# A change to a kernel

A Trainium2 kernel in Tile. Each change is traced through the code before it is run; then its result is given, and at the end why.

## The inputs

From the reference program:

~~~python
D_MODEL = 1024
BATCH = 1
SEQ = 1024
DEPTH = 1
N_META = 16
D_MIX = D_MODEL
EPS = 1e-6
DIFF_HEADS = 4
DIFF_QK_DIM = 64
DIFF_V_DIM = 2 * DIFF_QK_DIM
DIFF_WIDTH = DIFF_HEADS * DIFF_V_DIM
ATTN_BLOCK = 128
REL_BUCKETS = 32
REL_MAX_DIST = 128
HGRN_HEADS = 4
HGRN_EXPAND = 128
HGRN_WIDTH = D_MIX - DIFF_WIDTH
HGRN_HEAD_V = HGRN_WIDTH // HGRN_HEADS
HGRN_KDIM = HGRN_HEADS * HGRN_EXPAND
HGRN_CHUNK = 16
COL_SIZES = [DIFF_HEADS * 2 * DIFF_QK_DIM,
             DIFF_HEADS * 2 * DIFF_QK_DIM,
             DIFF_WIDTH,
             HGRN_KDIM,
             HGRN_KDIM,
             HGRN_WIDTH,
             HGRN_WIDTH]
IN_COLS = sum(COL_SIZES)
SPLITS = [int(s) for s in np.cumsum(COL_SIZES)[:-1]]
D_FF = 2816
CONV_WIDTH = 3
kernel_name = "hymba_diffattn_hgrn2_convffn_layer"
_drawn_inputs = setup_inputs
def setup_inputs(seed: int = 0) -> dict:
    key = jax.random.key(seed)
    ks = jax.random.split(key, 17)
    f32 = jnp.float32
    def nrm(k, shape, s):
        return jax.random.normal(k, shape, f32) * s
    def gain(k, shape):
        return 1.0 + 0.02 * jax.random.normal(k, shape, f32)
    return {
        "x": nrm(ks[0], (BATCH, SEQ, D_MODEL), 1.0),
        "meta_tokens": nrm(ks[1], (N_META, D_MODEL), 1.0),
        "rel_bias_table": nrm(ks[2], (REL_BUCKETS, DIFF_HEADS), 0.5),
        "hgrn_lb_logits": nrm(ks[3], (DEPTH + 1, HGRN_KDIM), 0.1),
        "ln_mix_pre": gain(ks[4], (DEPTH, D_MODEL)),
        "ln_mix_post": gain(ks[5], (DEPTH, D_MODEL)),
        "w_in": nrm(ks[6], (DEPTH, D_MODEL, IN_COLS), D_MODEL ** -0.5),
        "diff_lambda": nrm(ks[7], (DEPTH, 4, DIFF_QK_DIM), 0.1),
        "diff_subln": gain(ks[8], (DEPTH, DIFF_V_DIM)),
        "hgrn_gnorm": gain(ks[9], (DEPTH, HGRN_HEAD_V)),
        "w_out": nrm(ks[10], (DEPTH, D_MIX, D_MODEL), D_MIX ** -0.5),
        "ln_ffn_pre": gain(ks[11], (DEPTH, D_MODEL)),
        "ln_ffn_post": gain(ks[12], (DEPTH, D_MODEL)),
        "w_ffn_up": nrm(ks[13], (DEPTH, D_MODEL, 2 * D_FF), D_MODEL ** -0.5),
        "ffn_conv_w": nrm(ks[14], (DEPTH, CONV_WIDTH, 2 * D_FF), CONV_WIDTH ** -0.5),
        "ffn_conv_b": nrm(ks[15], (DEPTH, 2 * D_FF), 0.01),
        "w_ffn_down": nrm(ks[16], (DEPTH, D_FF, D_MODEL), D_FF ** -0.5),
    }
def setup_inputs(seed=0):
    import zlib
    import numpy as np
    out = dict(_drawn_inputs(seed))
    spreads = {}
    factors = {'ln_mix_post': 3.299,
     'diff_subln': 4.154,
     'hgrn_gnorm': 5.17,
     'ln_ffn_pre': 3.39,
     'ln_ffn_post': 4.999,
     'ffn_conv_b': 6.939}
    for name, (base, spread) in spreads.items():
        noise = np.random.default_rng([zlib.crc32(name.encode()), seed]).standard_normal(out[name].shape)
        drawn = base * np.exp(spread * noise) if base else spread * noise
        out[name] = __import__('jax').numpy.asarray(drawn.astype(out[name].dtype))
    for name, factor in factors.items():
        out[name] = (out[name] * factor).astype(out[name].dtype)
    return out
~~~

## The kernel

This version passes the check below. Parts that the changes do not touch are left out, as marked.

~~~python
import math
from contextlib import ExitStack
import concourse.bass as bass
import concourse.tile as tile
from concourse import mybir
from concourse._compat import with_exitstack
from concourse.masks import make_identity
F32 = mybir.dt.float32
F32R = mybir.dt.float32r
I32 = mybir.dt.int32
AF = mybir.ActivationFunctionType
ALU = mybir.AluOpType
AX = mybir.AxisListType
PSUM = bass.MemoryType.PSUM
P = 128
META = 16
SEQ = 1024
L = META + SEQ
D = 1024
KD = D // P
DFF = 2816
NF = DFF // P
HEADS = 4
NBLK = 9
EPS = 1e-6
BIG = 9.0e18
NEG = -3.0e38
GROUPS = [(0, 3), (3, 6), (6, 9)]
WIN = [(0, 342), (342, 342), (684, 340)]
AT = SEQ + 2
KORD = [4, 5, 6, 7, 0, 1, 2, 3]
def start(i):
    return 0 if i == 0 else META + P * (i - 1)
def rows(i):
    return META if i == 0 else P
def interleave(dense, sides, fill):
    sides = list(sides)
    live = True
    def feed(budget):
        nonlocal live
        while live and budget > 0:
            c = next(dense, False)
            if c is False:
                live = False
            elif c is None:
                return
            else:
                budget -= c
    while sides:
        for s in list(sides):
            if next(s, False) is False:
                sides.remove(s)
            feed(fill)
    feed(1e12)
@with_exitstack
def layer_kernel(ctx: ExitStack, tc: tile.TileContext, x, meta, table, lbl, gpre, gpost, win,
                 lamv, subln, gnorm, wout, gfpre, gfpost, wup, cw, cb, wdown, onehot, masks, out):
    nc = tc.nc
    V, A, G, T, SY = nc.vector, nc.scalar, nc.gpsimd, nc.tensor, nc.sync
    dump = globals().get("_DUMP")
    def pool(name, bufs, side="left", space=None):
        kw = {"side": side} if space is None else {"space": space}
        cm = tc.tile_pool(name=name, bufs=bufs, reuse_waits="tile", **kw)
        return cm, cm.__enter__()
    def close(*cms):
        for cm in cms:
            cm.__exit__(None, None, None)
    A.preload_act_table_set("natural_log_exp_and_others")
    ctx.enter_context(tc.manual_schedule(engines={mybir.EngineType.PE}))
    c_cm, cp = pool("const", 1)
    w_cm, wp = pool("weights", 1, "right")
    d_cm, dp = pool("scratch", 1, space=bass.MemoryType.DRAM)
    p_cm, pp = pool("ps", 2, space=PSUM)
    def const(shape, name, dt=F32):
        return cp.tile(shape, dt, tag=name, name=name)
# ... lines 76 to 91 left out
    hsc = dp.tile([SEQ, D], F32, tag="hsc", name="hsc")
    rsc = dp.tile([HEADS, P * 384], F32, tag="rsc", name="rsc")
    def ps_in(name):
        return pp.tile([P, 512], F32, tag="ip", name=name)
    def ps_m(name):
        return pp.tile([P, 512], F32, tag="m", name=name)
    def ps_s(name):
        return pp.tile([P, 2, 512], F32, tag="S", name=name)
    def split(hi, lo, raw, eng=None):
        A.copy(hi, raw)
        (eng or G).tensor_tensor(lo, raw, hi.bitcast(F32), op=ALU.subtract)
    def load_split(src, name, where=None, bufs=4):
        raw = wp.tile([P, 512], F32, tag="wr", name=f"wr_{name}", bufs=3)
        hi = (where or wp).tile([P, 512], F32R, tag="wh", name=f"wh_{name}", bufs=bufs)
        lo = (where or wp).tile([P, 512], F32R, tag="wl", name=f"wl_{name}", bufs=bufs)
        SY.dma_start(raw, src)
        split(hi, lo, raw)
        return hi, lo
    def rstd_of(dst, ss, n):
        A.activation(dst, ss, AF.Ln, bias=eps[: dst.shape[0]], scale=1.0 / n)
        A.activation(dst, dst, AF.Exp, scale=-0.5)
    mx_cm, mxp = pool("mix", 1)
    mixT = mxp.tile([P, 8, L], F32, tag="mixT", name="mixT")
    at_cm, atp = pool("at", 1)
    ahi = atp.tile([P, KD, L], F32R, tag="ahi", name="ahi")
    alo = atp.tile([P, KD, L], F32R, tag="alo", name="alo")
    h_cm, hp = pool("hgrn", 1, "right")
    z_cm, zp = pool("pre", 2, "right")
    def load_m(m, name, where=None, bufs=4):
        return [load_split(win[m][:, 512 * c: 512 * (c + 1)], f"{name}_{c}", where, bufs) for c in range(2)]
    def proj_group(g, parts, name, evac):
        b0, b1 = GROUPS[g]
        t0, t1 = start(b0), start(b1 - 1) + P
        n = t1 - t0
        pt = ps_in(f"pi_{name}_{g}")
        cost = max(115.0, 0.42 * n)
        for k in range(KD):
            hi, lo = parts[k // 4]
            s = slice(P * (k % 4), P * (k % 4 + 1))
            T.matmul(pt[:, :n], hi[:, s], ahi[:, k, t0:t1], start=(k == 0), stop=False)
            yield cost
            T.matmul(pt[:, :n], hi[:, s], alo[:, k, t0:t1], start=False, stop=False)
            yield cost
            T.matmul(pt[:, :n], lo[:, s], ahi[:, k, t0:t1], start=False, stop=(k == KD - 1))
            if k == KD - 1:
                evac(g, b0, b1, t0, t1, pt[:, :n])
            yield cost
    gb = zp.tile([P, D], F32, tag="gb", name="gb", bufs=1)
    first = {}
    def pre_block(i):
        r = rows(i)
        xt = zp.tile([P, D], F32, tag="xt", name=f"xt{i}", bufs=3)
        SY.dma_start(xt[:r], meta if i == 0 else x[P * (i - 1): P * i, :])
        if i == 0:
            SY.dma_start(gb, gpre.to_broadcast([P, D]))
        xs = zp.tile([P, D], F32, tag="xs", name=f"xs{i}")
        ss = zp.tile([P, 1], F32, tag="ss", name=f"ss{i}")
        A.activation(xs[:r], xt[:r], AF.Square, accum_out=ss[:r])
        rstd_of(ss[:r], ss[:r], D)
        V.scalar_tensor_tensor(xs[:r], xt[:r], ss[:r], gb[:r], ALU.mult, ALU.mult)
        for half in range(2):
            pt = ps_m(f"px{i}_{half}")
            for j in range(4):
                k = 4 * half + j
                T.transpose(pt[:, j * r:(j + 1) * r], xs[:r, P * k: P * (k + 1)], ident[:r, :r])
            pv = pt[:, : 4 * r].rearrange("p (k t) -> p k t", k=4)
            s = slice(start(i), start(i) + r)
            ks = slice(4 * half, 4 * half + 4)
            A.copy(ahi[:, ks, s], pv)
            V.tensor_tensor(alo[:, ks, s], pv, ahi[:, ks, s].bitcast(F32), op=ALU.subtract)
            yield
    def smalls():
        SY.dma_start(mask, masks)
        lg = zp.tile([P, 2, HEADS], F32, tag="lg", name="lg", bufs=1)
        SY.dma_start(lg, lbl)
        SY.dma_start(sub8, subln)
        V.tensor_scalar(sub8, sub8, 0.8, None, ALU.mult)
        SY.dma_start(gn, gnorm)
        SY.dma_start(cwt, cw)
        SY.dma_start(cbt, cb)
        lmx = zp.tile([P, HEADS], F32, tag="lmx", name="lmx", bufs=1)
        V.tensor_tensor(lmx, lg[:, 0], lg[:, 1], op=ALU.max)
        for l in range(2):
            V.tensor_tensor(lg[:, l], lg[:, l], lmx, op=ALU.subtract)
        A.activation(lg, lg, AF.Exp)
        V.tensor_tensor(lmx, lg[:, 0], lg[:, 1], op=ALU.add)
        V.reciprocal(lmx, lmx)
        V.tensor_tensor(lb, lg[:, 0], lmx, op=ALU.mult)
        V.tensor_scalar(omlb, lb, -1.0, 1.0, ALU.mult, ALU.add)
    def bias_tables():
        lv = zp.tile([P, 4, 64], F32, tag="lv", name="lv", bufs=1)
        SY.dma_start(lv, lamv.to_broadcast([P, 256]))
        le = zp.tile([P, 2], F32, tag="le", name="le", bufs=1)
        for l in range(2):
            V.tensor_tensor(lv[:, 2 * l], lv[:, 2 * l], lv[:, 2 * l + 1], op=ALU.mult)
            V.reduce_sum(le[:, l:l + 1], lv[:, 2 * l], axis=AX.X)
        A.activation(le, le, AF.Exp)
        V.tensor_tensor(nlam, le[:, 1:2], le[:, 0:1], op=ALU.subtract)
        V.tensor_scalar(nlam, nlam, -(0.8 - 0.6 * math.exp(0.0)), None, ALU.add)
        oh = zp.tile([32, 384], F32, tag="oh", name="oh", bufs=1)
        SY.dma_start(oh, onehot)
        tb = zp.tile([32, HEADS], F32, tag="tb", name="tb", bufs=1)
        SY.dma_start(tb, table)
        tbb = zp.tile([32, HEADS, P], F32, tag="tbb", name="tbb", bufs=1)
        V.tensor_copy(tbb, tb.rearrange("b (h o) -> b h o", o=1).to_broadcast([32, HEADS, P]))
        for h in range(HEADS):
            pt = ps_m(f"pb{h}")
            T.matmul(pt[:, :384], tbb[:, h], oh, start=True, stop=True)
            rb = zp.tile([P, 384], F32, tag="rb", name=f"rb{h}", bufs=1)
            V.tensor_copy(rb, pt[:, :384])
            V.tensor_scalar(rb[:, :256], rb[:, :256], rb[:, 0:1], None, ALU.subtract)
            G.memset(rb[:, 256:], NEG)
            SY.dma_start(rsc[h].rearrange("(p c) -> p c", p=P), rb)
            yield
    def to_nat(dst, srcT, b0, b1, name):
        pt = ps_m(f"pn_{name}")
        j0 = b0
        if b0 == 0:
            T.transpose(pt[:META, 256:384], srcT[:, :META], ident)
            A.copy(dst[:META, 0], pt[:META, 256:384])
            j0 = 1
        off = start(j0) - start(b0)
        n = b1 - j0
        for j in range(n):
            T.transpose(pt[:, P * j: P * (j + 1)], srcT[:, off + P * j: off + P * (j + 1)], ident)
        A.copy(dst[:, j0:b1], pt[:, : P * n].rearrange("p (j c) -> p j c", c=P))
    def sigmoid(dst, e, src):
        A.activation(e, src, AF.Exp, scale=-1.0)
        V.tensor_scalar(e, e, BIG, None, ALU.min)
        A.activation(e, e, AF.Ln, bias=one)
        A.activation(dst, e, AF.Exp, scale=-1.0)
    late = []
    def hgrn_in(h):
        t = {
            "f": hp.tile([P, L], F32, tag="f", name=f"f{h}"),
            "kr": hp.tile([P, L], F32, tag="kr", name=f"kr{h}"),
            "vn": hp.tile([P, NBLK, P], F32, tag="vn", name=f"vn{h}"),
            "qf": mixT[:, 4 + h],
            "gate": mixT[:, h],
            "h": h,
        }
        def sg(nm):
            return hp.tile([P, 384], F32, tag="sg", name=f"sg_{nm}", bufs=2)
        def ev_f(g, b0, b1, t0, t1, pt):
            fs = t["f"][:, t0:t1]
            sigmoid(fs, sg(f"f{h}_{g}")[:, : t1 - t0], pt)
            V.tensor_scalar(fs, fs, omlb[:, h:h + 1], lb[:, h:h + 1], ALU.mult, ALU.add)
            V.tensor_scalar(t["kr"][:, t0:t1], fs, -1.0, 1.0, ALU.mult, ALU.add)
        def ev_q(g, b0, b1, t0, t1, pt):
            A.mul(t["qf"][:, t0:t1], pt, 128 ** -0.5)
        def ev_i(g, b0, b1, t0, t1, pt):
            ht = hp.tile([P, 384], F32, tag="ht", name=f"ht{h}_{g}", bufs=3)
            V.tensor_copy(ht[:, : t1 - t0], pt)
            late.append((t["vn"], ht, b0, b1, f"vh{h}_{g}"))
        def ev_g(g, b0, b1, t0, t1, pt):
            s = sg(f"g{h}_{g}")[:, : t1 - t0]
            V.tensor_copy(t["gate"][:, t0:t1], pt)
            sigmoid(s, s, pt)
            V.tensor_tensor(t["gate"][:, t0:t1], t["gate"][:, t0:t1], s, op=ALU.mult)
        return t, [(16 + h, f"hf{h}", ev_f), (12 + h, f"hq{h}", ev_q), (20 + h, f"hi{h}", ev_i), (24 + h, f"hg{h}", ev_g)]
    def flush():
        while late:
            to_nat(*late.pop(0))
    def hgrn_unit(t, u, sh):
        h = t["h"]
        f, kr, vn, qf, gate = t["f"], t["kr"], t["vn"], t["qf"], t["gate"]
        b0, b1 = [(0, 1), (1, 3), (3, 6), (6, 9)][u]
        n = b1 - b0
        C = rows(b0)
        t0, t1 = start(b0), start(b0) + n * C
        N = n * C
        levels = int(math.log2(C))
        krv, qfv = kr[:, t0:t1], qf[:, t0:t1]
        nm = f"{h}_{u}"
        am = hp.tile([P, 3, P], F32, tag="am", name=f"am{nm}", bufs=2)
# ... lines 267 to 274 left out
        tt = hp.tile([P, 384], F32, tag="tt", name=f"tt{nm}", bufs=2)
# ... lines 276 to 300 left out
        kn = hp.tile([P, 3, P], F32, tag="ht", name=f"kn{nm}", bufs=3)
# ... lines 302 to 309 left out
        for c in range(nn):
            T.matmul(pu[:, c * P:(c + 1) * P], kn[:C, c], vn[:C, b0 + c], start=True, stop=True)
        states = [sh["state"]]
        for c in range(nn):
            ns = hp.tile([P, P], F32, tag="st", name=f"st{nm}_{c}", bufs=5)
            if states[-1] is None:
                V.tensor_copy(ns, pu[:, c * P:(c + 1) * P])
            else:
                V.scalar_tensor_tensor(ns, states[-1], prev[:, c:c + 1], pu[:, c * P:(c + 1) * P], ALU.mult, ALU.add)
            states.append(ns)
        sh["state"] = states[nn]
        sh["done"] = u + 1
        yield 1
        po = ps_s(f"po{nm}")[:, 0]
        for c in range(n):
            cs = slice(c * C, (c + 1) * C)
            T.matmul(po[:, cs], vn[:C, b0 + c], am[:C, c, :C], start=True, stop=(states[c] is None))
            if states[c] is not None:
                T.matmul(po[:, cs], states[c], qfv[:, cs], start=False, stop=True)
        yield from normed(mixT[:, 4 + h, t0:t1], po[:, :N], N, gn, nm, gate[:, t0:t1])
    def normed(dst, src, N, gain, nm, gate=None):
        sq = hp.tile([P, 384], F32, tag="sq", name=f"sq{nm}", bufs=1)
        A.activation(sq[:, :N], src, AF.Square)
        yield 1
        pss = ps_m(f"ss{nm}")
        T.matmul(pss[:, :N], ones, sq[:, :N], start=True, stop=True)
        rs = hp.tile([P, 384], F32, tag="rs", name=f"rs{nm}", bufs=1)
        rstd_of(rs[:, :N], pss[:, :N], 128.0)
        V.scalar_tensor_tensor(dst, src, gain, rs[:, :N], ALU.mult, ALU.mult)
        if gate is not None:
            V.tensor_tensor(dst, dst, gate, op=ALU.mult)
        yield 1
    def hgrn_workers(t):
        sh = {"done": 0, "state": None}
        def work(us):
            for u in us:
                yield from hgrn_unit(t, u, sh)
        return [work([0, 2]), work([1, 3])]
    def attn_in(h):
        qs = [ap_.tile([P, L], F32R, tag=f"q{m}", name=f"q{m}_{h}") for m in range(2)]
        ks = [ap_.tile([P, L], F32R, tag=f"k{m}", name=f"k{m}_{h}") for m in range(2)]
        kl = ap_.tile([P, L], F32R, tag="kl", name=f"kl{h}")
        vn = ap_.tile([P, NBLK, P], F32, tag="avn", name=f"avn{h}")
        rr = ap_.tile([P, 256], F32, tag="rr", name=f"rr{h}")
        SY.dma_start(rr, rsc[h][127:127 + P * 383].rearrange("(p c) -> p c", c=383)[:, :256])
        own = [slice(0, 64), slice(64, 128)]
        oth = [slice(64, 128), slice(0, 64)]
        def ev_q(g, b0, b1, t0, t1, pt):
            for m in range(2):
                A.mul(qs[m][own[m], t0:t1], pt[own[m]], 0.125)
                V.scalar_tensor_tensor(qs[m][oth[m], t0:t1], pt[own[m]], 0.125, qs[m][own[m], t0:t1].bitcast(F32), ALU.mult, ALU.subtract)
        def ev_k(g, b0, b1, t0, t1, pt):
            for m in range(2):
                A.copy(ks[m][own[m], t0:t1], pt[own[m]])
                V.tensor_tensor(kl[own[m], t0:t1], pt[own[m]], ks[m][own[m], t0:t1].bitcast(F32), op=ALU.subtract)
                V.tensor_copy(ks[m][oth[m], t0:t1], ks[m][own[m], t0:t1].bitcast(F32))
        def ev_v(g, b0, b1, t0, t1, pt):
            vt = ap_.tile([P, 384], F32, tag="vt", name=f"vt{h}_{g}", bufs=1)
            A.copy(vt[:, : t1 - t0], pt)
            late.append((vn, vt, b0, b1, f"va{h}_{g}"))
        return (qs, ks, kl, vn, rr), [(h, f"dq{h}", ev_q), (4 + h, f"dk{h}", ev_k), (8 + h, f"dv{h}", ev_v)]
    def attn(h, tens, done=None):
        qs, ks, kl, vn, rr = tens
        pend = {}
        def scores(i):
            r = rows(i)
            q0 = start(i)
            W = q0 + r
            nm = f"{h}_{i}"
            pb = ap_.tile([P, 2, L], F32, tag="pb", name=f"pb{nm}", bufs=2)
            st = ap_.tile([P, 12], F32, tag="st", name=f"ast{nm}", bufs=3)
            pend[i] = pb
            nearw = min(256, W)
            j0 = P if i == 0 else 256 - nearw
            def qk_mm(dst, m, c0, n):
                ms = slice(64 * m, 64 * m + 64)
                T.matmul(dst, qs[m][:, q0:q0 + r], ks[m][:, c0:c0 + n], start=True, stop=False)
                T.matmul(dst, qs[m][ms, q0:q0 + r], kl[ms, c0:c0 + n], start=False, stop=True)
            nmx, sm, rc = st[:r, 0:2], st[:r, 2:4], st[:r, 4:6]
            if W <= 512:
                S = ps_s(f"S{nm}")
                for m in range(2):
                    qk_mm(S[:r, m, :W], m, 0, W)
                near = S[:r, :, W - nearw:W]
                V.tensor_tensor(near, near, rr[:r, j0:j0 + nearw].rearrange("p (o c) -> p o c", o=1).to_broadcast([r, 2, nearw]), op=ALU.add)
                V.tensor_reduce(nmx, S[:r, :, :W], axis=AX.X, op=ALU.max, negate=True)
                for m in range(2):
                    A.activation(pb[:r, m, :W], S[:r, m, :W], AF.Exp, bias=nmx[:, m:m + 1], accum_out=sm[:, m:m + 1])
            else:
                for m in range(2):
                    S = ps_s(f"S{nm}_{m}")
                    hw = (W if W <= 912 else 528) // 2
                    for p_ in range(2):
                        qk_mm(S[:r, p_, :hw], m, p_ * hw, hw)
                    mx = nmx[:, m:m + 1]
                    if W <= 912:
                        near = S[:r, 1, hw - 256:hw]
                        V.tensor_tensor(near, near, rr[:r], op=ALU.add)
                        V.tensor_reduce(mx, S[:r, :, :hw], axis=AX.XY, op=ALU.max, negate=True)
                        A.activation(pb[:r, m, :W].rearrange("p (a c) -> p a c", a=2), S[:r, :, :hw], AF.Exp, bias=mx, accum_out=sm[:, m:m + 1])
                    else:
                        E = ps_m(f"E{nm}_{m}")
                        qk_mm(E[:r], m, 528, 512)
                        V.tensor_tensor(E[:r, 256:], E[:r, 256:], rr[:r], op=ALU.add)
                        ex = st[:r, 6 + 2 * m:8 + 2 * m]
                        V.tensor_reduce(ex[:, 0:1], S[:r, :, :hw], axis=AX.XY, op=ALU.max, negate=True)
                        V.tensor_reduce(ex[:, 1:2], E[:r], axis=AX.X, op=ALU.max, negate=True)
                        V.tensor_tensor(mx, ex[:, 0:1], ex[:, 1:2], op=ALU.min)
                        A.activation(pb[:r, m, :528].rearrange("p (a c) -> p a c", a=2), S[:r, :, :hw], AF.Exp, bias=mx, accum_out=ex[:, 0:1])
                        A.activation(pb[:r, m, 528:W], E[:r], AF.Exp, bias=mx, accum_out=ex[:, 1:2])
                        V.tensor_tensor(sm[:, m:m + 1], ex[:, 0:1], ex[:, 1:2], op=ALU.add)
                    if m == 0:
                        yield 1
            V.reciprocal(rc, sm)
            V.tensor_tensor(rc[:, 1:2], rc[:, 1:2], nlam[:r], op=ALU.mult)
            V.tensor_scalar(pb[:r, 0, :W], pb[:r, 0, :W], rc[:, 0:1], None, ALU.mult)
            V.scalar_tensor_tensor(pb[:r, 0, :W], pb[:r, 1, :W], rc[:, 1:2], pb[:r, 0, :W], ALU.mult, ALU.add)
            yield 1
        def values(i):
            r = rows(i)
            q0 = start(i)
            W = q0 + r
# ... lines 432 to 435 left out
            for pi, blks in enumerate(pieces):
                pt = ps_m(f"pt{nm}_{pi}")
                b = rows(blks[0])
                nb = len(blks)
                if pi:
                    at = ap_.tile([P, 512], F32, tag="at", name=f"at{nm}_{pi}", bufs=2)
                else:
                    at = ap_.tile([META, P], F32, tag="at0", name=f"at{nm}", bufs=2)
                for jj, j in enumerate(blks):
                    T.transpose(pt[:b, jj * r:(jj + 1) * r], pb[:r, 0, start(j):start(j) + b], ident[:r, :r])
                (V.tensor_copy if pi % 2 else A.copy)(at[:b, : nb * r], pt[:b, : nb * r])
                ats.append(at)
                if pi or i == 0:
                    yield 1
            po = ps_m(f"pa{nm}")
            for pi, blks in enumerate(pieces):
                b = rows(blks[0])
                for jj, j in enumerate(blks):
                    T.matmul(po[:, :r], vn[:b, j], ats[pi][:b, jj * r:(jj + 1) * r], start=(j == 0), stop=(j == i))
            A.copy(mixT[:, h, q0:W], po[:, :r])
            if done is not None or i % 3 == 2:
                t0 = q0 if done is not None else start(i - 2)
                yield from normed(mixT[:, h, t0:W], mixT[:, h, t0:W], W - t0, sub8, f"a{nm}")
                if done is not None:
                    done.add(i)
            else:
                yield 1
        yield from scores(0)
        for i in range(NBLK):
            if i + 1 < NBLK:
                yield from scores(i + 1)
            yield from values(i)
    def dense(tiles, preload=None):
        parts = preload
        for idx, (m, name, evac) in enumerate(tiles):
            if parts is None:
                parts = load_m(m, name)
            nxt = load_m(tiles[idx + 1][0], tiles[idx + 1][1]) if idx + 1 < len(tiles) else None
            for g in range(3):
                for step, c in enumerate(proj_group(g, parts, name, evac)):
                    if step == 8:
                        flush()
                    yield c
            parts = nxt
        flush()
    t_h, tiles = hgrn_in(0)
    for i in range(3):
        for _ in pre_block(i):
            pass
        if i == 0:
            parts = [load_m(tiles[0][0], tiles[0][1])]
    parts.append(load_m(tiles[1][0], tiles[1][1]))
    smalls()
    parts.append(load_m(tiles[2][0], tiles[2][1], zp))
    parts.append(load_m(tiles[3][0], tiles[3][1], zp))
    def head0(g):
        for j, (m, name, evac) in enumerate(tiles):
            yield from proj_group(g, parts[j], name, evac)
            flush()
    def pre_blocks(bs):
        for i in bs:
            yield from pre_block(i)
    interleave(head0(0), [pre_blocks([3, 4, 5])], 1900)
    interleave(head0(1), [pre_blocks([6, 7, 8])], 2600)
    interleave(head0(2), [bias_tables()], 2600)
    close(z_cm)
    at_p_cm, ap_ = pool("attn", 1, "right")
    y0 = wo = None
    finished = set()
    for h in range(HEADS):
        t_a, tiles_a = attn_in(h)
        interleave(dense(tiles_a), hgrn_workers(t_h), 620)
        if h < HEADS - 1:
            t_n, tiles_h = hgrn_in(h + 1)
            interleave(dense(tiles_h), [attn(h, t_a)], 1050)
            t_h = t_n
    close(at_cm)
    wo_cm, wop = pool("wo", 8)
    y_cm, yp = pool("y0", 1)
    ma_cm, map_ = pool("mixsplit", 2)
    y0 = yp.tile([P, NBLK, 512], F32, tag="y0", name="y0")
    ssy = yp.tile([P, NBLK, 4], F32, tag="ssy", name="ssy")
    def load_wo(n):
        res = []
        for k in KORD:
            raw = wp.tile([P, 512], F32, tag="wr", name=f"wor{n}_{k}", bufs=3)
            SY.dma_start(raw, wout[P * k: P * (k + 1), 512 * n: 512 * (n + 1)])
            hi = wop.tile([P, 512], F32R, tag="woh", name=f"woh{n}_{k}")
            lo = wop.tile([P, 512], F32R, tag="wol", name=f"wol{n}_{k}")
            split(hi, lo, raw, V if n and k % 2 else G)
            res.append((k, hi, lo))
        return res
    def tok(i):
        return (2, 14) if i == 0 else (P, start(i))
    def out_half(n, i, half, py, wo):
        r, t0 = tok(i)
        mh = map_.tile([P, 4, P], F32R, tag="mh", name=f"mh{n}_{i}_{half}")
        ml = map_.tile([P, 4, P], F32R, tag="ml", name=f"ml{n}_{i}_{half}")
        k0 = wo[4 * half][0]
        src = mixT[:, k0:k0 + 4, t0:t0 + r]
        A.copy(mh[:, :, :r], src)
        V.tensor_tensor(ml[:, :, :r], src, mh[:, :, :r].bitcast(F32), op=ALU.subtract)
        for j in range(4):
            k, hi, lo = wo[4 * half + j]
            T.matmul(py[:r], mh[:, j, :r], hi, start=(half + j == 0), stop=False)
            yield 216
            T.matmul(py[:r], mh[:, j, :r], lo, start=False, stop=False)
            yield 216
            T.matmul(py[:r], ml[:, j, :r], hi, start=False, stop=(half == 1 and j == 3))
            yield 216
    def out_first():
        wo = load_wo(0)
        pys = {}
        for i in range(NBLK + 1):
            if i < NBLK:
                pys[i] = ps_in(f"py0_{i}")
                yield from out_half(0, i, 0, pys[i], wo)
            if i:
                p = i - 1
                while p not in finished:
                    yield None
                r = tok(p)[0]
                py = pys.pop(p)
                yield from out_half(0, p, 1, py, wo)
                V.tensor_copy(y0[:r, p], py[:r])
                jk = map_.tile([P, 512], F32, tag="jk", name=f"jk{p}", bufs=1)
                A.activation(jk[:r], py[:r], AF.Square, accum_out=ssy[:r, p, 0:1])
    interleave(out_first(), [attn(HEADS - 1, t_a, finished)], 1100)
    close(at_p_cm, h_cm)
    if dump:
        dump(nc, "mixT", mixT)
    a_cm, a2p = pool("a2", 1, "right")
    bhi = a2p.tile([P, KD, AT], F32R, tag="bhi", name="bhi")
    blo = a2p.tile([P, KD, AT], F32R, tag="blo", name="blo")
    b_cm, bp = pool("p2b", 2, "right")
    q_cm, qp = pool("p2", 2, "right")
    gpo = qp.tile([P, D], F32, tag="gpo", name="gpo", bufs=1)
    SY.dma_start(gpo, gpost.to_broadcast([P, D]))
    gfb = qp.tile([P, D], F32, tag="gfb", name="gfb", bufs=1)
    SY.dma_start(gfb, gfpre.to_broadcast([P, D]))
    wo = load_wo(1)
    a2t = {}
    def post(i, py):
        r, t0 = tok(i)
        xh = qp.tile([P, D], F32, tag="xh", name=f"xh{i}")
        SY.dma_start(xh[:r], meta[14:16, :] if i == 0 else x[P * (i - 1): P * i, :])
        a2 = bp.tile([P, D], F32, tag="a2", name=f"a2_{i}", bufs=1)
        tmp = qp.tile([P, 512], F32, tag="tmp", name=f"tmp{i}", bufs=1)
        s1, s2 = ssy[:r, i, 1:2], ssy[:r, i, 2:3]
        A.activation(tmp[:r], py[:r], AF.Square, accum_out=s1)
        V.tensor_tensor(s1, s1, ssy[:r, i, 0:1], op=ALU.add)
        rstd_of(s1, s1, D)
        V.scalar_tensor_tensor(y0[:r, i], y0[:r, i], s1, gpo[:r, :512], ALU.mult, ALU.mult)
        V.scalar_tensor_tensor(tmp[:r], py[:r], s1, gpo[:r, 512:], ALU.mult, ALU.mult)
        G.tensor_tensor(xh[:r, :512], xh[:r, :512], y0[:r, i], op=ALU.add)
        V.tensor_tensor(xh[:r, 512:], xh[:r, 512:], tmp[:r], op=ALU.add)
        if i:
            SY.dma_start(hsc[P * (i - 1): P * i, :], xh)
        A.activation(a2[:r], xh[:r], AF.Square, accum_out=s2)
        rstd_of(s2, s2, D)
        V.scalar_tensor_tensor(a2[:r], xh[:r], s2, gfb[:r], ALU.mult, ALU.mult)
        a2t[i] = a2
    def trans(i):
        r, t0 = tok(i)
        a2 = a2t.pop(i)
        cs = slice(t0 - 14, t0 - 14 + r)
        for half in range(2):
            pt = ps_m(f"pa2_{i}_{half}")
            for j in range(4):
                k = 4 * half + j
                T.transpose(pt[:, j * r:(j + 1) * r], a2[:r, P * k: P * (k + 1)], ident[:r, :r])
            pv = pt[:, : 4 * r].rearrange("p (k t) -> p k t", k=4)
            ks = slice(4 * half, 4 * half + 4)
            A.copy(bhi[:, ks, cs], pv)
            V.tensor_tensor(blo[:, ks, cs], pv, bhi[:, ks, cs].bitcast(F32), op=ALU.subtract)
    def load_up(m):
        return [load_split(wup[m][:, 512 * c: 512 * (c + 1)], f"u{m}_{c}") for c in range(2)]
    for i in range(NBLK):
        py = ps_in(f"py1_{i}")
        if i == NBLK - 1:
            nxt = load_up(0)
        for half in range(2):
            for _ in out_half(1, i, half, py, wo):
                pass
            if half == 0 and i >= 2:
                trans(i - 2)
        post(i, py)
    close(q_cm, ma_cm, y_cm, wo_cm, mx_cm)
    g_cm, gpool = pool("g", NF)
    s_cm, sp = pool("gsplit", 2)
    v_cm, cv = pool("conv", 2)
    gt = {}
    def up_win(ft, side, w, parts, pt):
        m = ft + NF * side
        o0, n = WIN[w]
        for k in range(KD):
            hi, lo = parts[k // 4]
            s = slice(P * (k % 4), P * (k % 4 + 1))
            bs = slice(o0, o0 + n + 2)
            T.matmul(pt[:, :n + 2], hi[:, s], bhi[:, k, bs], start=(k == 0), stop=False)
            T.matmul(pt[:, :n + 2], hi[:, s], blo[:, k, bs], start=False, stop=False)
            T.matmul(pt[:, :n + 2], lo[:, s], bhi[:, k, bs], start=False, stop=(k == KD - 1))
        c = cv.tile([P, 344], F32, tag=f"c{side}", name=f"c{m}_{w}", bufs=2 if side else 3)
        c = c[:, :n]
        gs = gt[ft][:, o0:o0 + n]
        A.activation(c, pt[:, 2:n + 2], AF.Identity, bias=cbt[:, m:m + 1], scale=cwt[:, m, 2:3])
        V.scalar_tensor_tensor(c, pt[:, 1:n + 1], cwt[:, m, 1:2], c, ALU.mult, ALU.add)
        V.scalar_tensor_tensor(c, pt[:, 0:n], cwt[:, m, 0:1], c, ALU.mult, ALU.add)
        if side == 0:
# ... lines 645 to 647 left out
    def gtile(ft):
        gt[ft] = gpool.tile([P, SEQ], F32, tag="g", name=f"g{ft}")
    gtile(0)
    first = [nxt, load_up(NF)]
# ... lines 652 to 658 left out
    def ps_b(name):
        return p3.tile([P, 512], F32, tag="b", name=name)
# ... lines 661 to 674 left out
    f_cm, fp = pool("fin", 2, "right")
    yd = fp.tile([P, 8, 512], F32, tag="yd", name="yd", bufs=1)
    ssd = fp.tile([P, 8, 2], F32, tag="ssd", name="ssd", bufs=1)
    gfo = fp.tile([P, D], F32, tag="gfo", name="gfo", bufs=1)
    SY.dma_start(gfo, gfpost.to_broadcast([P, D]))
    TAIL = 3
    for n in range(2):
        py = [ps_b(f"pd{n}_{m}") for m in range(8)]
        def load(k):
            wh, wl = load_split(wdown[P * k: P * (k + 1), 512 * n: 512 * (n + 1)], f"d{n}_{k}")
            gh, gl = [], []
            for half in range(2):
                where, kw = (fp, {"bufs": 2 * TAIL}) if k >= NF - TAIL else (sp, {})
                a = where.tile([P, 512], F32R, tag="gh", name=f"gh{n}_{k}_{half}", **kw)
                b = where.tile([P, 512], F32R, tag="gl", name=f"gl{n}_{k}_{half}", **kw)
                src = gt[k][:, 512 * half: 512 * (half + 1)]
                A.copy(a, src)
                V.tensor_tensor(b, src, a.bitcast(F32), op=ALU.subtract)
                gh.append(a)
                gl.append(b)
            return wh, wl, gh, gl
        def mms(m, k, ld):
            wh, wl, gh, gl = ld
            s = slice(P * (m % 4), P * (m % 4 + 1))
            T.matmul(py[m], gh[m // 4][:, s], wh, start=(k == 0), stop=False)
            T.matmul(py[m], gh[m // 4][:, s], wl, start=False, stop=False)
            T.matmul(py[m], gl[m // 4][:, s], wh, start=False, stop=(k == NF - 1))
        lds = {0: load(0)}
        for k in range(NF - TAIL):
            lds[k + 1] = load(k + 1)
            if n == 0 and k == 2:
                tc.keep_in_program_order(A.preload_act_table_set("natural_log_exp_and_others"))
            for m in range(8):
                mms(m, k, lds[k])
        for k in range(NF - TAIL + 1, NF):
            lds[k] = load(k)
        for m in range(8):
            for k in range(NF - TAIL, NF):
                mms(m, k, lds[k])
            s_ = ssd[:, m, n:n + 1]
            sq = fp.tile([P, 512], F32, tag="sq", name=f"fsq{n}_{m}")
            A.activation(sq, py[m], AF.Square, accum_out=s_)
            if n == 0:
                V.tensor_tensor(yd[:, m], py[m], gfo[:, :512], op=ALU.mult)
                continue
            hh = fp.tile([P, D], F32, tag="hh", name=f"hh{m}", bufs=3)
            SY.dma_start(hh, hsc[P * m: P * (m + 1), :])
            V.tensor_tensor(s_, s_, ssd[:, m, 0:1], op=ALU.add)
            rstd_of(s_, s_, D)
            A.mul(yd[:, m], yd[:, m], s_)
            G.tensor_tensor(hh[:, :512], hh[:, :512], yd[:, m], op=ALU.add)
            tmp = fp.tile([P, 512], F32, tag="tmp", name=f"ft{n}_{m}")
            V.scalar_tensor_tensor(tmp, py[m], s_, gfo[:, 512:], ALU.mult, ALU.mult)
            V.tensor_tensor(hh[:, 512:], hh[:, 512:], tmp, op=ALU.add)
            SY.dma_start(out[P * m: P * (m + 1), :], hh)
    close(f_cm, s_cm, g_cm, p3_cm, d_cm, w_cm, c_cm)
_NAMES = ["x", "meta", "table", "lbl", "gpre", "gpost", "win", "lamv", "subln", "gnorm", "wout",
          "gfpre", "gfpost", "wup", "cw", "cb", "wdown", "onehot", "masks"]
def _arrays(inputs):
    import numpy as np
    def c(a):
        return np.ascontiguousarray(a)
# ... lines 737 to 771 left out
def kernel(**inputs):
# ... lines 773 to 777 left out
    feed, args = {}, []
    for name in _NAMES:
        a = arrays[name]
        feed[f"in_{name}_dram"] = a
        args.append(nc.dram_tensor(f"in_{name}_dram", a.shape, mybir.dt.from_np(a.dtype), kind="ExternalInput").ap())
    args.append(nc.dram_tensor("out_0_dram", (SEQ, D), F32, kind="ExternalOutput").ap())
# ... lines 784 to 788 left out
~~~

## The check

Each version is built for the chip and then run in the instruction-level simulator with its race detector on. The run must end, and the outputs must be finite and agree with the reference within bounds. A version can fail by a data race, a semaphore race, a deadlock, NaN or inf, wrong values, a read of memory that it has not written, or a refusal by the build. The simulator fills memory that was never written with NaN and refuses most reads of bytes that still belong to an earlier tile. Tile gives a tile its slot at its first write; tiles of one tag take their slots in the order in which the code first writes them, while other ready work may be reordered; a deadlock over slots is found when the kernel is built.

## Change 1, to the kernel above

~~~diff
--- before.py
+++ after.py
@@ -28,12 +28,11 @@
 GROUPS = [(0, 3), (3, 6), (6, 9)]
 WIN = [(0, 342), (342, 342), (684, 340)]
 AT = SEQ + 2
-KORD = [4, 5, 6, 7, 0, 1, 2, 3]
 def start(i):
     return 0 if i == 0 else META + P * (i - 1)
 def rows(i):
     return META if i == 0 else P
-def interleave(dense, sides, fill):
+def interleave(dense, sides, fill, lead=0):
     sides = list(sides)
     live = True
     def feed(budget):
@@ -46,6 +45,7 @@
                 return
             else:
                 budget -= c
+    feed(lead)
     while sides:
         for s in list(sides):
             if next(s, False) is False:
@@ -115,7 +115,7 @@
     at_cm, atp = pool("at", 1)
     ahi = atp.tile([P, KD, L], F32R, tag="ahi", name="ahi")
     alo = atp.tile([P, KD, L], F32R, tag="alo", name="alo")
-    h_cm, hp = pool("hgrn", 1, "right")
+    at_p_cm, ap_ = pool("attn", 1, "right")
     z_cm, zp = pool("pre", 2, "right")
     def load_m(m, name, where=None, bufs=4):
         return [load_split(win[m][:, 512 * c: 512 * (c + 1)], f"{name}_{c}", where, bufs) for c in range(2)]
@@ -137,13 +137,13 @@
                 evac(g, b0, b1, t0, t1, pt[:, :n])
             yield cost
     gb = zp.tile([P, D], F32, tag="gb", name="gb", bufs=1)
-    first = {}
+    xts = {}
+    def load_x(i):
+        xts[i] = zp.tile([P, D], F32, tag="xt", name=f"xt{i}", bufs=3)
+        SY.dma_start(xts[i][: rows(i)], meta if i == 0 else x[P * (i - 1): P * i, :])
     def pre_block(i):
         r = rows(i)
-        xt = zp.tile([P, D], F32, tag="xt", name=f"xt{i}", bufs=3)
-        SY.dma_start(xt[:r], meta if i == 0 else x[P * (i - 1): P * i, :])
-        if i == 0:
-            SY.dma_start(gb, gpre.to_broadcast([P, D]))
+        xt = xts.pop(i)
         xs = zp.tile([P, D], F32, tag="xs", name=f"xs{i}")
         ss = zp.tile([P, 1], F32, tag="ss", name=f"ss{i}")
         A.activation(xs[:r], xt[:r], AF.Square, accum_out=ss[:r])
@@ -227,7 +227,7 @@
             "kr": hp.tile([P, L], F32, tag="kr", name=f"kr{h}"),
             "vn": hp.tile([P, NBLK, P], F32, tag="vn", name=f"vn{h}"),
             "qf": mixT[:, 4 + h],
-            "gate": mixT[:, h],
+            "gate": hp.tile([P, L], F32, tag="gate", name=f"gate{h}"),
             "h": h,
         }
         def sg(nm):
@@ -327,23 +327,26 @@
             if states[c] is not None:
                 T.matmul(po[:, cs], states[c], qfv[:, cs], start=False, stop=True)
         yield from normed(mixT[:, 4 + h, t0:t1], po[:, :N], N, gn, nm, gate[:, t0:t1])
-    def normed(dst, src, N, gain, nm, gate=None):
-        sq = hp.tile([P, 384], F32, tag="sq", name=f"sq{nm}", bufs=1)
+    def normed(dst, src, N, gain, nm, gate=None, where=None):
+        where = where or hp
+        sq = where.tile([P, 384], F32, tag="sq", name=f"sq{nm}", bufs=1)
         A.activation(sq[:, :N], src, AF.Square)
         yield 1
         pss = ps_m(f"ss{nm}")
         T.matmul(pss[:, :N], ones, sq[:, :N], start=True, stop=True)
-        rs = hp.tile([P, 384], F32, tag="rs", name=f"rs{nm}", bufs=1)
+        rs = where.tile([P, 384], F32, tag="rs", name=f"rs{nm}", bufs=1)
         rstd_of(rs[:, :N], pss[:, :N], 128.0)
         V.scalar_tensor_tensor(dst, src, gain, rs[:, :N], ALU.mult, ALU.mult)
         if gate is not None:
             V.tensor_tensor(dst, dst, gate, op=ALU.mult)
         yield 1
-    def hgrn_workers(t):
+    def hgrn_workers(t, done=None):
         sh = {"done": 0, "state": None}
         def work(us):
             for u in us:
                 yield from hgrn_unit(t, u, sh)
+                if done is not None:
+                    done.update(range(*[(0, 1), (1, 3), (3, 6), (6, 9)][u]))
         return [work([0, 2]), work([1, 3])]
     def attn_in(h):
         qs = [ap_.tile([P, L], F32R, tag=f"q{m}", name=f"q{m}_{h}") for m in range(2)]
@@ -351,7 +354,6 @@
         kl = ap_.tile([P, L], F32R, tag="kl", name=f"kl{h}")
         vn = ap_.tile([P, NBLK, P], F32, tag="avn", name=f"avn{h}")
         rr = ap_.tile([P, 256], F32, tag="rr", name=f"rr{h}")
-        SY.dma_start(rr, rsc[h][127:127 + P * 383].rearrange("(p c) -> p c", c=383)[:, :256])
         own = [slice(0, 64), slice(64, 128)]
         oth = [slice(64, 128), slice(0, 64)]
         def ev_q(g, b0, b1, t0, t1, pt):
@@ -368,8 +370,9 @@
             A.copy(vt[:, : t1 - t0], pt)
             late.append((vn, vt, b0, b1, f"va{h}_{g}"))
         return (qs, ks, kl, vn, rr), [(h, f"dq{h}", ev_q), (4 + h, f"dk{h}", ev_k), (8 + h, f"dv{h}", ev_v)]
-    def attn(h, tens, done=None):
+    def attn(h, tens):
         qs, ks, kl, vn, rr = tens
+        SY.dma_start(rr, rsc[h][127:127 + P * 383].rearrange("(p c) -> p c", c=383)[:, :256])
         pend = {}
         def scores(i):
             r = rows(i)
@@ -453,13 +456,10 @@
                 for jj, j in enumerate(blks):
                     T.matmul(po[:, :r], vn[:b, j], ats[pi][:b, jj * r:(jj + 1) * r], start=(j == 0), stop=(j == i))
             A.copy(mixT[:, h, q0:W], po[:, :r])
-            if done is not None or i % 3 == 2:
-                t0 = q0 if done is not None else start(i - 2)
+            yield 1
+            if i % 3 == 2:
+                t0 = start(i - 2)
                 yield from normed(mixT[:, h, t0:W], mixT[:, h, t0:W], W - t0, sub8, f"a{nm}")
-                if done is not None:
-                    done.add(i)
-            else:
-                yield 1
         yield from scores(0)
         for i in range(NBLK):
             if i + 1 < NBLK:
@@ -478,90 +478,104 @@
                     yield c
             parts = nxt
         flush()
-    t_h, tiles = hgrn_in(0)
-    for i in range(3):
+    t_a, tiles = attn_in(0)
+    parts = []
+    load_x(1)
+    SY.dma_start(gb, gpre.to_broadcast([P, D]))
+    load_x(2)
+    load_x(0)
+    parts.append(load_m(tiles[0][0], tiles[0][1]))
+    for i in (1, 2, 0):
         for _ in pre_block(i):
             pass
-        if i == 0:
-            parts = [load_m(tiles[0][0], tiles[0][1])]
-    parts.append(load_m(tiles[1][0], tiles[1][1]))
+        load_x(i + 3 if i else 3)
+        if i == 1:
+            parts.append(load_m(tiles[1][0], tiles[1][1]))
+    third = [ap_.tile([P, 4, 512], F32R, tag="pb", name=f"w3{c}", bufs=2) for c in range(2)]
+    parts.append([])
+    for c in range(2):
+        raw = wp.tile([P, 512], F32, tag="wr", name=f"wr3_{c}", bufs=3)
+        SY.dma_start(raw, win[tiles[2][0]][:, 512 * c: 512 * (c + 1)])
+        split(third[c][:, 0], third[c][:, 1], raw)
+        parts[2].append((third[c][:, 0], third[c][:, 1]))
     smalls()
-    parts.append(load_m(tiles[2][0], tiles[2][1], zp))
-    parts.append(load_m(tiles[3][0], tiles[3][1], zp))
     def head0(g):
         for j, (m, name, evac) in enumerate(tiles):
             yield from proj_group(g, parts[j], name, evac)
             flush()
     def pre_blocks(bs):
         for i in bs:
+            if i in (6, 7, 8) or i == 3:
+                pass
             yield from pre_block(i)
-    interleave(head0(0), [pre_blocks([3, 4, 5])], 1900)
-    interleave(head0(1), [pre_blocks([6, 7, 8])], 2600)
+            if i + 3 < NBLK and i + 3 > 5:
+                load_x(i + 3)
+    interleave(head0(0), [pre_blocks([3, 4, 5])], 1200, 2600)
+    interleave(head0(1), [pre_blocks([6, 7, 8])], 1800, 1800)
     interleave(head0(2), [bias_tables()], 2600)
     close(z_cm)
-    at_p_cm, ap_ = pool("attn", 1, "right")
-    y0 = wo = None
+    h_cm, hp = pool("hgrn", 1, "right")
     finished = set()
     for h in range(HEADS):
-        t_a, tiles_a = attn_in(h)
-        interleave(dense(tiles_a), hgrn_workers(t_h), 620)
+        t_h, tiles_h = hgrn_in(h)
+        interleave(dense(tiles_h), [attn(h, t_a)], 1050)
         if h < HEADS - 1:
-            t_n, tiles_h = hgrn_in(h + 1)
-            interleave(dense(tiles_h), [attn(h, t_a)], 1050)
-            t_h = t_n
+            t_a, tiles_a = attn_in(h + 1)
+            interleave(dense(tiles_a), hgrn_workers(t_h), 620)
     close(at_cm)
-    wo_cm, wop = pool("wo", 8)
+    wo_cm, wop = pool("wo", 9)
     y_cm, yp = pool("y0", 1)
     ma_cm, map_ = pool("mixsplit", 2)
     y0 = yp.tile([P, NBLK, 512], F32, tag="y0", name="y0")
     ssy = yp.tile([P, NBLK, 4], F32, tag="ssy", name="ssy")
     def load_wo(n):
         res = []
-        for k in KORD:
+        for k in range(KD):
             raw = wp.tile([P, 512], F32, tag="wr", name=f"wor{n}_{k}", bufs=3)
             SY.dma_start(raw, wout[P * k: P * (k + 1), 512 * n: 512 * (n + 1)])
             hi = wop.tile([P, 512], F32R, tag="woh", name=f"woh{n}_{k}")
             lo = wop.tile([P, 512], F32R, tag="wol", name=f"wol{n}_{k}")
             split(hi, lo, raw, V if n and k % 2 else G)
-            res.append((k, hi, lo))
+            res.append((hi, lo))
         return res
     def tok(i):
         return (2, 14) if i == 0 else (P, start(i))
-    def out_half(n, i, half, py, wo):
+    def out_part(n, i, k0, k1, py, wo, first, last, eng):
         r, t0 = tok(i)
-        mh = map_.tile([P, 4, P], F32R, tag="mh", name=f"mh{n}_{i}_{half}")
-        ml = map_.tile([P, 4, P], F32R, tag="ml", name=f"ml{n}_{i}_{half}")
-        k0 = wo[4 * half][0]
-        src = mixT[:, k0:k0 + 4, t0:t0 + r]
-        A.copy(mh[:, :, :r], src)
-        V.tensor_tensor(ml[:, :, :r], src, mh[:, :, :r].bitcast(F32), op=ALU.subtract)
-        for j in range(4):
-            k, hi, lo = wo[4 * half + j]
-            T.matmul(py[:r], mh[:, j, :r], hi, start=(half + j == 0), stop=False)
+        mh = map_.tile([P, 4, P], F32R, tag="mh", name=f"mh{n}_{i}_{k0}")
+        ml = map_.tile([P, 4, P], F32R, tag="ml", name=f"ml{n}_{i}_{k0}")
+        src = mixT[:, k0:k1, t0:t0 + r]
+        A.copy(mh[:, : k1 - k0, :r], src)
+        eng.tensor_tensor(ml[:, : k1 - k0, :r], src, mh[:, : k1 - k0, :r].bitcast(F32), op=ALU.subtract)
+        for k in range(k0, k1):
+            hi, lo = wo[k]
+            j = k - k0
+            T.matmul(py[:r], mh[:, j, :r], hi, start=(first and j == 0), stop=False)
             yield 216
             T.matmul(py[:r], mh[:, j, :r], lo, start=False, stop=False)
             yield 216
-            T.matmul(py[:r], ml[:, j, :r], hi, start=False, stop=(half == 1 and j == 3))
+            T.matmul(py[:r], ml[:, j, :r], hi, start=False, stop=(last and k == k1 - 1))
             yield 216
+    wo0 = load_wo(0)
+    def out_last(p):
+        r = tok(p)[0]
+        py = ps_in(f"pz{p}")
+        yield from out_part(0, p, 7, 8, py, wo0, True, True, V)
+        V.tensor_tensor(y0[:r, p], y0[:r, p], py[:r], op=ALU.add)
+        A.activation(py[:r], y0[:r, p], AF.Square, accum_out=ssy[:r, p, 0:1])
     def out_first():
-        wo = load_wo(0)
-        pys = {}
-        for i in range(NBLK + 1):
-            if i < NBLK:
-                pys[i] = ps_in(f"py0_{i}")
-                yield from out_half(0, i, 0, pys[i], wo)
-            if i:
-                p = i - 1
-                while p not in finished:
-                    yield None
-                r = tok(p)[0]
-                py = pys.pop(p)
-                yield from out_half(0, p, 1, py, wo)
-                V.tensor_copy(y0[:r, p], py[:r])
-                jk = map_.tile([P, 512], F32, tag="jk", name=f"jk{p}", bufs=1)
-                A.activation(jk[:r], py[:r], AF.Square, accum_out=ssy[:r, p, 0:1])
-    interleave(out_first(), [attn(HEADS - 1, t_a, finished)], 1100)
-    close(at_p_cm, h_cm)
+        for i in range(NBLK):
+            py = ps_in(f"py0_{i}")
+            yield from out_part(0, i, 0, 4, py, wo0, True, False, V)
+            yield from out_part(0, i, 4, 7, py, wo0, False, True, V)
+            A.copy(y0[: tok(i)[0], i], py[: tok(i)[0]])
+        for p in range(6):
+            while p not in finished:
+                yield None
+            yield from out_last(p)
+    interleave(out_first(), hgrn_workers(t_h, finished), 800)
+    wo = load_wo(1)
+    close(h_cm, at_p_cm)
     if dump:
         dump(nc, "mixT", mixT)
     a_cm, a2p = pool("a2", 1, "right")
@@ -573,7 +587,6 @@
     SY.dma_start(gpo, gpost.to_broadcast([P, D]))
     gfb = qp.tile([P, D], F32, tag="gfb", name="gfb", bufs=1)
     SY.dma_start(gfb, gfpre.to_broadcast([P, D]))
-    wo = load_wo(1)
     a2t = {}
     def post(i, py):
         r, t0 = tok(i)
@@ -615,11 +628,14 @@
         if i == NBLK - 1:
             nxt = load_up(0)
         for half in range(2):
-            for _ in out_half(1, i, half, py, wo):
+            for _ in out_part(1, i, 4 * half, 4 * half + 4, py, wo, half == 0, half == 1, V if half else G):
                 pass
             if half == 0 and i >= 2:
                 trans(i - 2)
         post(i, py)
+        if i < 3:
+            for _ in out_last(6 + i):
+                pass
     close(q_cm, ma_cm, y_cm, wo_cm, mx_cm)
     g_cm, gpool = pool("g", NF)
     s_cm, sp = pool("gsplit", 2)
@@ -700,6 +716,10 @@
             T.matmul(py[m], gh[m // 4][:, s], wl, start=False, stop=False)
             T.matmul(py[m], gl[m // 4][:, s], wh, start=False, stop=(k == NF - 1))
         lds = {0: load(0)}
+        hhs = {}
+        if n == 1:
+            for m in range(8):
+                hhs[m] = fp.tile([P, D], F32, tag="hh", name=f"hh{m}", bufs=6)
         for k in range(NF - TAIL):
             lds[k + 1] = load(k + 1)
             if n == 0 and k == 2:
@@ -708,6 +728,8 @@
                 mms(m, k, lds[k])
         for k in range(NF - TAIL + 1, NF):
             lds[k] = load(k)
+        for m in hhs:
+            SY.dma_start(hhs[m], hsc[P * m: P * (m + 1), :])
         for m in range(8):
             for k in range(NF - TAIL, NF):
                 mms(m, k, lds[k])
@@ -717,8 +739,7 @@
             if n == 0:
                 V.tensor_tensor(yd[:, m], py[m], gfo[:, :512], op=ALU.mult)
                 continue
-            hh = fp.tile([P, D], F32, tag="hh", name=f"hh{m}", bufs=3)
-            SY.dma_start(hh, hsc[P * m: P * (m + 1), :])
+            hh = hhs.pop(m)
             V.tensor_tensor(s_, s_, ssd[:, m, 0:1], op=ALU.add)
             rstd_of(s_, s_, D)
             A.mul(yd[:, m], yd[:, m], s_)
~~~

### Trace

1. Hunks in order.
- `KORD` removed; `interleave` gains `lead`.
- Pool `attn` opens where `hgrn` did; `hgrn` opens after `close(z_cm)`.
- `load_x` split from `pre_block` (tag `xt`, 3 slots).
- `gate` becomes an `hp` tile; `normed` gains `where`; `hgrn_workers` gains `done`.
- The `rr` DMA moves into `attn`; `attn` loses `done`.
- Prologue projects attention head 0; third weight pair sits in tag `pb`.
- Head loop: attention first, HGRN second.
- `wo` 9 slots; `out_part`, `out_last`, new `out_first`; `load_wo(1)` moves before `close(h_cm, at_p_cm)`.
- `out_last(6 + i)` in the second-half loop.
- `hh` gets 6 slots, with all eight loads issued early.

2. `xt` slots. Loads go 1, 2, 0, then 4 after `pre_block(1)`, 5 after `pre_block(2)`, 3 after `pre_block(0)`. `pre_blocks([3, 4, 5])` loads 6, 7, 8 after each block; for i = 6, 7, 8, `i + 3 < NBLK` is false. Every `xts.pop(i)` finds its entry, and each new load follows the last reads of one earlier tile, so at most three are live. `gb` is loaded before the first `pre_block`. Group g needs blocks 3g to 3g+2, finished before `head0(g)` is traced.

3. `third` in tag `pb`. Its size is 4·512·4 = 8192 bytes against 2·1040·4 = 8320, so the slot does not grow. Planes 0 and 1 are written by `split` and only those are read. Both slots are held until `head0(2)` ends; the first real `pb` write comes in `attn(0)`, later. `wh`/`wl` in `wp` have four slots for `parts[0]` and `parts[1]`, which is exactly four. `vt` (1 slot) is drained by the `flush()` after each `proj_group`.

4. Names. `ap_` exists before `attn_in(0)`. `hp` is first used by `hgrn_in(0)`, after the pool opens; `normed` called from `attn` resolves `hp` then too. `rr` now loads in `attn(h)`, after `bias_tables` wrote `rsc`; `scores(0)` reads it next. Right-side pools close in stack order: `pre`, then `hgrn`, `attn`.

5. `gate` and `mixT`. `attn(h)` writes `mixT[:, h]` while `dense(tiles_h)` writes gate, so the old alias would clash; the separate tile closes that. `gate{h+1}` is written only after `hgrn_workers` of head h is fully traced. `qf = mixT[:, 4 + h]` is written in `dense(tiles_h)` before the workers. `q0`..`avn` of head h+1 (1 slot) are written after `attn(h)` finishes. The body of `hgrn_unit` is partly left out.

6. SBUF. During the last interleave `attn` stays open beside `hgrn`, as before; growth is `gate` 4160 plus one more `woh`/`wol` slot 4096, less `jk` 2048, while `at` (66560) is already closed. In the head loop growth is 4160 bytes; the total cannot be formed, since constants and some lines of `hgrn_unit` are left out. In the final phase `hh` grows by 3·4096 = 12288 bytes; `g` is 90112, `fin` about 16384+4096+24576+24576+8192, `gsplit` 8192, `weights` 22528, summing near 199 KB before constants and whatever of `a2`/`conv` the unseen lines leave open. A refusal for space is possible but not shown.

7. `out_first`. Trip i: `out_part(0, i, 0, 4)` with `start` on k = 0, then k = 4..6 with `stop` on k = 6, all into one `ip` tile, then `A.copy` into `y0[:, i]`. These read heads finished in the loop; k = 7 is deferred. `out_last(p)` opens its own group on `pz{p}`, adds to `y0`, and writes `ssy[:, p, 0]`. ScalarE writes fp32 into PSUM, which is a legal dtype. `finished` gets {0}, {1,2}, {3,4,5}, {6,7,8}; after the sides end it holds all, so `feed(1e12)` does not stop on a `None`. `post(i)` for i ≤ 5 finds `ssy[i, 0]` written; 6, 7, 8 are written after `post(0..2)`, before `post(6)`. GpSimd in `out_part` for half 0 reads `mixT` and `mh` in SBUF only.

8. `woh`/`wol` slots. Pool `wo` has 9 slots per tag. `wo0 = load_wo(0)` takes 8. `wo = load_wo(1)` writes k = 0 into the ninth slot; k = 1..7 need seven freed slots. `wo0[0..6]` are last read in `out_first` at i = 8, so seven are free. `wo0[7]` stays live until `out_last(8)`. Live count is 8 + 1 = 9, equal to the slot count. Does the order of assignment make a cycle? A slot is handed out from the free pool at first write, so `woh1_7` can take the slot of `wo0[6]` rather than wait on `wo0[7]`. With strict rotation, tile 17 (index 16) would not exist: tiles are indices 0..15, index n reuses index n−9, so index 15 reuses index 6 and index 7 is never reused. Either reading closes it.

9. `ip` slots in the second-half loop. `py1_i` is read last in `post(i)`, then `pz{6+i}` is written; two slots suffice. `mh`/`ml` (2 slots): per trip two tiles plus one for `out_last`, each released after its matmuls. `trans(i - 2)` and `a2` (1 slot) are unchanged in order.

10. `hh`. For n = 1 eight DMAs are issued into 6 slots on the SP queue. `hh6` needs `hh0` released, which happens after `SY.dma_start(out[0:128], hh)`, traced later on the same queue. If the SP stream kept traced order, `hh6`'s load would block the store that frees it. `manual_schedule` pins only PE; a tile gets its slot at first write and other ready work may be reordered, so the store of `hh0` can be placed before the load of `hh6`. The dependencies themselves hold no cycle: the store of `hh0` needs `py[0]`, `yd`, `hh0`, none of which depend on `hh6`. The eight loads are of one tag and keep their order 0..7. PE work `mms` needs only `lds`, loaded earlier. `hsc` rows were written in `post(1..8)`.

11. `sq`/`rs` (1 slot). In `attn`, `normed` is now entered after a `yield`; `attn` is the only side there, and `dense` evacuations use `sg` and `ht`. Between the two HGRN workers the `normed` sequence is the same yield pattern as before: `sq` written, yield, matmul read. With fills changed only the dense side's position shifts, and `out_first` uses `ip`, `mh`, `ml`, which the workers' printed lines do not touch.

12. Weighing. No certain fault follows from the steps. The riskiest new access is the early `SY.dma_start(hhs[m], ...)` with eight tiles in six slots, closed by the absence of any dependency of the `out` store on `hh6` and by only PE being pinned; a slot deadlock is the first alternative, a space refusal the second. The forecast is a pass.

Verdict before the run: it passes the check (chance of passing: 62 in 100).

### Result

The version passed the check.

## Why change 1 passed

A near version produced NaN or inf:

~~~text
NonfiniteError: rsc_89 has 32768 nan elements, 100%
~~~

From that version to this one:

~~~diff
--- before.py
+++ after.py
@@ -355,5 +355,4 @@
         vn = ap_.tile([P, NBLK, P], F32, tag="avn", name=f"avn{h}")
         rr = ap_.tile([P, 256], F32, tag="rr", name=f"rr{h}")
-        SY.dma_start(rr, rsc[h][127:127 + P * 383].rearrange("(p c) -> p c", c=383)[:, :256])
         own = [slice(0, 64), slice(64, 128)]
         oth = [slice(64, 128), slice(0, 64)]
@@ -374,4 +373,5 @@
     def attn(h, tens):
         qs, ks, kl, vn, rr = tens
+        SY.dma_start(rr, rsc[h][127:127 + P * 383].rearrange("(p c) -> p c", c=383)[:, :256])
         pend = {}
         def scores(i):
~~~

The change moves `t_a, tiles = attn_in(0)` to the head of the prologue, while the only writer of `rsc`, `SY.dma_start(rsc[h].rearrange("(p c) -> p c", p=P), rb)` in `bias_tables`, is traced only in `interleave(head0(2), [bias_tables()], 2600)`. The rule comes from the code's trace order. A read is ordered after the writes traced before it, so a read traced first waits on no writer.

In the kernel before the change, the `rr` load sat in `attn_in`. There it was safe, because `attn_in(h)` was first called in the head loop, after `bias_tables`. The near version kept it in `attn_in`, so head 0's load read `rsc[0]` unwritten. The message agrees: `rsc_89 has 32768 nan elements, 100%`, and 128 × 256 = 32768 is exactly the `[:, :256]` view loaded into `rr`. On a chip that load would likely bring stale DRAM bytes into head 0's score bias (not run).

This version issues the load as the first instruction of `attn(h, tens)`. That generator first advances in `interleave(dense(tiles_h), [attn(h, t_a)], 1050)`, after all four `rsc` stores are traced, and before `scores(0)` reads `rr`. The `rr` tile is still declared in `attn_in`, but it takes its slot at this first write.

The trace in hindsight. Step 4 decided it: "`rr` now loads in `attn(h)`, after `bias_tables` wrote `rsc`", though step 12 ranked the `hh` loads as the riskiest access instead. Step 6's "summing near 199 KB" holds: its `fin` terms already count `hh` 6·4096 = 24576 and `sq` plus `tmp` 4096+4096 = 8192, `weights` is 6144+8192+8192 = 22528, and the listed terms sum to 198656 before constants. Step 8's "index 7 is never reused" holds. The pass settles the space doubt of step 6 and the `hh` slot deadlock of step 10 for the build. Steps 5, 6 and 11 rested partly on left-out lines of `hgrn_unit`; step 10 rested on the scheduler's reordering.

To carry over. When a setup function is called earlier than before, check every DMA inside it against the traced position of the instruction that writes its source, DRAM scratch tiles included. A load traced ahead of the only writer of its source reads unwritten bytes.
